# A change to a kernel

A Trainium2 kernel in Tile. Each change is traced through the code before it is run; then its result is given, and at the end why.

## The inputs

From the reference program:

~~~python
D_MODEL = 1024
BATCH = 1
SEQ = 512
DEPTH = 2
N_META = 16
DN_HEADS = 4
DN_DK = 128
DN_DV = 128
DN_KEY = DN_HEADS * DN_DK
DN_VAL = DN_HEADS * DN_DV
CONV_W = 4
CHUNK = 64
SA_HEADS = 8
SA_DH = 64
SA_W = SA_HEADS * SA_DH
IDX_HEADS = 8
IDX_DH = 64
K_MAX = 256
Q_BLOCK = 128
ROPE_THETA = 10000.0
MIX_W = DN_VAL + SA_W
N_GROUPS = 4
EXP_PER_GROUP = 8
N_EXPERTS = N_GROUPS * EXP_PER_GROUP
TOP_K_IN_GROUP = 2
D_EXPERT = 256
DEEPNORM_ALPHA = (2.0 * DEPTH) ** 0.25
DEEPNORM_BETA = (8.0 * DEPTH) ** -0.25
SPLIT_SIZES = (DN_KEY, DN_KEY, DN_VAL, DN_VAL, DN_HEADS, DN_HEADS,
               SA_W, SA_W, SA_W, IDX_HEADS * IDX_DH, IDX_DH, IDX_HEADS)
SPLIT_POINTS = tuple(int(s) for s in np.cumsum(SPLIT_SIZES)[:-1])
D_IN_PROJ = int(sum(SPLIT_SIZES))
VALUE_COLS = (2, 8)
kernel_name = 'hybrid_deltanet_dsa_hmoe'
F32 = jnp.float32
_drawn_inputs = setup_inputs
def setup_inputs(seed: int = 0) -> dict:
    key = jax.random.key(seed)
    ks = jax.random.split(key, 20)
    nrm = lambda k, shape, s: jax.random.normal(k, shape, F32) * s
    d_sc = D_MODEL ** -0.5
    col_scale = np.concatenate([np.full((s,), DEEPNORM_BETA if i in VALUE_COLS else 1.0, np.float32)
                                for i, s in enumerate(SPLIT_SIZES)])
    dt = jnp.exp(jax.random.uniform(ks[5], (DEPTH, DN_HEADS), F32, math.log(1e-3), math.log(1e-1)))
    return {
        'x': nrm(ks[0], (BATCH, SEQ, D_MODEL), 1.0),
        'meta_tokens': nrm(ks[1], (N_META, D_MODEL), 1.0),
        'w_in': nrm(ks[2], (DEPTH, D_MODEL, D_IN_PROJ), d_sc) * jnp.asarray(col_scale),
        'conv_w': nrm(ks[3], (DEPTH, CONV_W, 2 * DN_KEY + DN_VAL), CONV_W ** -0.5),
        'a_log': jnp.log(jax.random.uniform(ks[4], (DEPTH, DN_HEADS), F32, 1.0, 16.0)),
        'dt_bias': dt + jnp.log(-jnp.expm1(-dt)),
        'dn_norm_g': 1.0 + nrm(ks[6], (DEPTH, DN_DV), 0.02),
        'w_out': nrm(ks[7], (DEPTH, MIX_W, D_MODEL), MIX_W ** -0.5 * DEEPNORM_BETA),
        'ln1_g': 1.0 + nrm(ks[8], (DEPTH, D_MODEL), 0.02),
        'ln1_b': nrm(ks[9], (DEPTH, D_MODEL), 0.02),
        'w_grp': nrm(ks[10], (DEPTH, D_MODEL, N_GROUPS), d_sc),
        'b_grp': nrm(ks[11], (DEPTH, N_GROUPS), 0.01),
        'w_rtr': nrm(ks[12], (DEPTH, D_MODEL, N_EXPERTS), d_sc),
        'b_rtr': nrm(ks[13], (DEPTH, N_EXPERTS), 0.01),
        'w1': nrm(ks[14], (DEPTH, N_EXPERTS, D_MODEL, D_EXPERT), d_sc),
        'w3': nrm(ks[15], (DEPTH, N_EXPERTS, D_MODEL, D_EXPERT), d_sc),
        'w2': nrm(ks[16], (DEPTH, N_EXPERTS, D_EXPERT, D_MODEL), D_EXPERT ** -0.5 * DEEPNORM_BETA),
        'ln2_g': 1.0 + nrm(ks[17], (DEPTH, D_MODEL), 0.02),
        'ln2_b': nrm(ks[18], (DEPTH, D_MODEL), 0.02),
    }
def setup_inputs(seed=0):
    import zlib
    import numpy as np
    out = dict(_drawn_inputs(seed))
    spreads = {}
    factors = {'dn_norm_g': 8.0, 'b_grp': 5.812, 'b_rtr': 6.286}
    for name, (base, spread) in spreads.items():
        noise = np.random.default_rng([zlib.crc32(name.encode()), seed]).standard_normal(out[name].shape)
        drawn = base * np.exp(spread * noise) if base else spread * noise
        out[name] = __import__('jax').numpy.asarray(drawn.astype(out[name].dtype))
    for name, factor in factors.items():
        out[name] = (out[name] * factor).astype(out[name].dtype)
    return out
~~~

## The kernel

This version passes the check below. Parts that the changes do not touch are left out, as marked.

~~~python
import contextlib
import itertools
import math
from contextlib import ExitStack
import concourse.bass as bass
import concourse.tile as tile
from concourse import mybir
from concourse.bass import ds
from concourse._compat import with_exitstack
F32 = mybir.dt.float32
F32R = mybir.dt.float32r
BF = mybir.dt.bfloat16
I32 = mybir.dt.int32
AF = mybir.ActivationFunctionType
OP = mybir.AluOpType
# ... lines 16 to 18 left out
P = 128
T = 528
NT = 5
OFF = [0, 16, 144, 272, 400]
CNT = [16, 128, 128, 128, 128]
D = 1024
KT = 8
HALF = 264
DEPTH = 2
MISC = 116
ALPHA = (2.0 * DEPTH) ** 0.25
TKB = 1536.0
NEG = -1e30
GONE = -3e38
# ... lines 33 to 39 stand in the diff
C_TK = C_TOK + 5
C_REV = C_TK + 20
C_ST = C_REV + 32
C_TH = C_ST + 128
N_CST = C_TH + 8
def _mm(nc, out, lhsT, rhs, start=True, stop=True):
    return nc.tensor.matmul(out, lhsT=lhsT, rhs=rhs, start=start, stop=stop)
@with_exitstack
def trunk(ctx, tc, a, out, dbg=None, depth=DEPTH, stop=None):
# ... lines 49 to 55 left out
    wpool = ctx.enter_context(tc.tile_pool(name="weights", bufs=3))
    tpool = ctx.enter_context(tc.tile_pool(name="temps", bufs=8))
    mpool = ctx.enter_context(tc.tile_pool(name="mats", bufs=2))
    spool = ctx.enter_context(tc.tile_pool(name="small", bufs=2))
# ... lines 60 to 64 left out
    def unit(name, dt=F32):
        return upool.tile([P, 4 * T], dt, name=name, tag="u")
    def temp(name, tag="t"):
        return tpool.tile([P, T + 3], F32, name=name, tag=tag, bufs={"t": 5, "r": 2}[tag])
# ... lines 69 to 75 left out
    def warm(n):
        p = po_("warm")
        for _ in range(n):
# ... lines 79 to 83 left out
    def rotary():
        ru = unit("ru")
# ... lines 86 to 88 left out
    def residual():
        hu = [unit(f"hu{j}") for j in range(2)]
        return [h0] + [hu[(t - 1) // 2][:, (t - 1) % 2 * D:(t - 1) % 2 * D + D] for t in range(1, NT)], hu
    def fetch(h, src, tiles=range(1, NT)):
# ... lines 93 to 113 left out
    def bcast(src, l, n, name, pool=spool):
# ... lines 115 to 117 left out
    def row_bcast(t):
        for j in range(2):
            c = slice(512 * j, 512 * j + 512)
            p = pa("lnp")
            _mm(nc, p, ones[0:1], t[0:1, c])
            nc.scalar.copy(t[:, c], p)
    def row_quarters(dst, norm, l):
        for q in range(4):
            src = a["lnq"][l, norm, q:q + 1]
            nc.sync.dma_start(dst[32 * q:32 * q + 32, 0:D // 2],
                              bass.AP(tensor=src.tensor, offset=src.offset, ap=[[0, 32], [1, D // 2]]))
    def rpow(dst, src, expo, w, n=P):
        return nc.gpsimd.tensor_tensor(dst, src, expo[:n, :w], op=OP.pow)
    def transposed(t, emit):
        n = CNT[t]
        for j in range(2):
            p = (pa, pb)[j]("tp")
            for k in range(4):
                ins = nc.tensor.transpose(p[:, k * P:k * P + n], h[t][:n, (4 * j + k) * P:(4 * j + k + 1) * P],
                                          ident[:n, :n])
            emit(j, p.rearrange("p (k c) -> p k c", k=4)[:, :, :n])
        return ins
    def split(hi, lo, src, lo_engine):
        return nc.scalar.copy(hi, src), lo_engine.tensor_tensor(lo, src, hi, op=OP.subtract)
    def transposed_h(tiles, hh, hl):
        last = []
        for t in tiles:
            def emit(j, p, t=t):
                sl = (slice(None), slice(None), slice(OFF[t], OFF[t] + CNT[t]))
                hi = hh[j].rearrange("p (k c) -> p k c", k=4)[sl]
                lo = hl[j].rearrange("p (k c) -> p k c", k=4)[sl]
                last[:] = split(hi, lo, p, nc.vector)
            last.insert(0, transposed(t, emit))
        return last
    def transposed_meta(hh, hl):
        p = pa("tpm")
        for c in range(2):
            ins = nc.tensor.transpose(p[:, c * P:(c + 1) * P], mq[:, c * P:(c + 1) * P], ident)
        src = p[:, 0:2 * P].rearrange("p (c q r) -> p q c r", c=2, q=4)
        for j in range(2):
            hi, lo = (x[j].rearrange("p (q c t) -> p q c t", q=2, c=2)[:, :, :, 0:16] for x in (hh, hl))
            last = split(hi, lo, src[:, 2 * j:2 * j + 2, :, 0:16], nc.vector)
        return [ins, *last]
    def split_units():
        return [[unit(f"h{w}{j}", F32R) for j in range(2)] for w in "hl"]
    def weights(l, ct, m=P, src="w_in", extra=None):
        raw = wpool.tile([P, D], F32, name="wr", tag="wl", bufs=4)[:, :KT * m]
        nc.sync.dma_start(raw, a[src][l, ct][:, :KT * m])
        if extra is not None:
# ... lines 167 to 173 stand in the diff
        nc.sync.dma_start(gw, a["w_r"][l])
        lcol = spool.tile([P, 2, KT], F32, name="lcol")
        nc.sync.dma_start(lcol, a["ln1_c"][l])
        ng = spool.tile([P, 1], F32, name="ng")
        nc.sync.dma_start(ng, a["ng"][l])
        return gw, lcol, ng, bcast(a["alog"], l, 4, "alog"), bcast(a["dtb"], l, 4, "dtb"), bcast(a["b_r"], l, 36, "br")
    def scaled_router(dst, gw, lcol):
        nc.gpsimd.tensor_tensor(dst, gw, lcol[:, 0, :, None].to_broadcast([P, KT, 36]), op=OP.mult)
    def channel_sums(gw, lcol):
        part = spool.tile([P, 2, 36], F32, name="part", bufs=1)
        nc.vector.tensor_scalar(part[:, 1, :], gw[:, 0, :], lcol[:, 1, 0:1], None, op0=OP.mult)
        for k in range(1, KT):
# ... lines 186 to 191 left out
    def behind_marks():
        stack = contextlib.ExitStack()
        for ins in marks:
            stack.enter_context(tc.issue_after(ins.ins))
# ... lines 196 to 206 left out
    held = [None, None]
    for l in range(depth):
# ... lines 209 to 215 left out
        tiles_q = range(NT) if l + 1 < DEPTH else range(1, NT)
        q0 = OFF[tiles_q[0]]
        rows = T - q0
# ... lines 219 to 221 left out
        def clear_rows(i):
            if i == 0:
                cleared[:] = [unit("zr")[:, 0:zw // 2]]
# ... lines 225 to 228 left out
        cw = spool.tile([P, 48], F32, name="cw", bufs=1)
        nc.sync.dma_start(cw, a["conv"][l])
        wts, loaded = {}, []
        def load_part(pair, j, queue=nc.sync):
            w = unit(f"we{j}")
            src = (a["w13"][l, j] if j < 4 else a["w2"][l, j - 4])[2 * pair:2 * pair + 2]
            loaded[:] = [queue.dma_start(w[:, 0:2048].rearrange("p (e c) -> p e c", e=2), src.rearrange("e p c -> p e c"))]
            wts.setdefault(pair, []).append([w[:, 1024 * c:1024 * c + 1024] for c in range(2)])
# ... lines 237 to 239 left out
        def project(ct, evac, m=P, src="w_in", x=(hh, hl), c0=0, between=None, w=None):
            hi, lo = w or weights(l, ct, m, src)
            w = (T - c0) // 2
            for half in range(2):
                p = pa("pj")[:m, :w]
                cols = slice(c0 + half * w, c0 + (half + 1) * w)
                for wt, i in ((hi, 0), (hi, 1), (lo, 0)):
                    for k in range(KT):
                        xs = slice((k % 4) * T + cols.start, (k % 4) * T + cols.stop)
                        _mm(nc, p, wt[:, k * m:(k + 1) * m], x[i][k // 4][:, xs], start=(wt is hi and i == 0 and k == 0),
                            stop=(wt is lo and k == KT - 1))
                evac(cols, p)
                if half == 0 and between:
                    between()
        def project_to(ct, dst, scale=1.0, m=P, **kw):
            def evac(cols, p):
                nc.scalar.activation(dst[:m, cols], p, AF.Copy, scale=scale)
            project(ct, evac, m, **kw)
        def apply_rope(dst, raw, eng, m=P, c0=0):
            sw = temp("sw")
            for b in range(0, m, 64):
                nc.sync.dma_start(sw[b:b + 32, c0:T], raw[b + 32:b + 64, c0:T])
                nc.sync.dma_start(sw[b + 32:b + 64, c0:T], raw[b:b + 32, c0:T])
            d = dst[:m, c0:]
            nc.gpsimd.tensor_tensor(sw[:m, c0:T], sw[:m, c0:T], rope[:m, 1, c0:], op=OP.mult)
            eng.tensor_tensor(d, raw[:m, c0:T], rope[:m, 0, c0:], op=OP.mult)
            eng.tensor_tensor(d, d, sw[:m, c0:T], op=OP.add)
# ... lines 267 to 270 left out
        kx = unit("kx", F32R)
# ... lines 272 to 279 left out
        sm = spool.tile([P, NT, MISC - 64], F32, name="sm", bufs=1)
# ... lines 281 to 296 left out
        at = sm[:, :, 12:16].rearrange("p t h -> p h t")
        G = 4 * NT
# ... lines 299 to 303 left out
        nc.scalar.activation(beta, bt, AF.Tanh, scale=0.5)
        nc.vector.tensor_scalar(beta, beta, 0.5, 0.5, op0=OP.mult, op1=OP.add)
        xa = gate("xa")
        nc.vector.tensor_tensor(xa, at, hb(dtb), op=OP.add)
        ea = gate("ea")
        nc.scalar.activation(ea, xa, AF.Abs)
        nc.scalar.activation(ea, ea, AF.Exp, scale=-1.0)
# ... lines 311 to 328 left out
        with tc.issue_after(soft.ins):
# ... lines 330 to 334 left out
        split(*gr, g, nc.vector)
        gf = g.rearrange("p h t -> p (h t)")
        p = pb("gcp")
        _mm(nc, p[:, 0:G], tri, gf)
        _mm(nc, p[:, 32:32 + G], ones, gf)
# ... lines 340 to 344 left out
        nc.vector.tensor_copy(gc.rearrange("p h t -> p (h t)"), p[:, 0:G])
        ekd = gate("ekd")
        nc.vector.tensor_tensor(ekd.rearrange("p h t -> p (h t)"), p[:, 32:32 + G], gc.rearrange("p h t -> p (h t)"),
                                op=OP.subtract)
        nc.scalar.activation(ekd, ekd, AF.Exp)
        egl = gate("egl")
        nc.scalar.activation(egl.rearrange("p h t -> p (h t)"), p[:, 32:32 + G], AF.Exp)
        egc = gate("egc")
        nc.scalar.activation(egc, gc, AF.Exp)
        scores = unit("scores")
        scratch = scores[:, 1344:]
        soff = (None, 0, 144, 416, 816)
        def stacked(dst, src):
            for c in range(2):
                s, o = slice(64 * c, 64 * c + 64), slice(64 - 64 * c, 128 - 64 * c)
                nc.scalar.copy(dst[c][s], src[s])
                nc.vector.tensor_tensor(dst[c][o], src[s], dst[c][s], op=OP.subtract)
        def index_queries(j):
            raw = temp("raw")
            project_to(28 + j, raw, 0.125, c0=16)
            apply_rope(raw[:, :T], raw, nc.vector, c0=16)
            stacked(qi, raw[:, 16:T])
        def key_tiles(w):
            return ((0, w),) if w <= 512 else ((0, HALF), (HALF, w))
        def index_scores(j):
            for t in range(1, NT):
                w, o = OFF[t] + P, OFF[t]
                sc = scores[:, soff[t]:soff[t] + w]
                for c in range(2):
# ... lines 374 to 380 left out
                    if hd == 0:
                        nc.scalar.activation(sc, r, AF.Copy, scale=wi[:, t, 0:1])
# ... lines 383 to 388 left out
        def select_keys(t):
            w, o = OFF[t] + P, OFF[t]
# ... lines 391 to 398 left out
        zt = unit("zt")
# ... lines 400 to 402 left out
        def blocks(x, n=4):
            return x.rearrange("p (t c) -> p t c", t=n)
        def heads_in(hd):
            dn = unit("dn")
            for part in (1, 0, 2):
                cin = temp("cin")
                nc.gpsimd.memset(cin[:, 0:3], 0.0)
# ... lines 410 to 416 stand in the diff
                th = cin[:, :T]
                nc.scalar.activation(th, dst, AF.Tanh)
                nc.vector.scalar_tensor_tensor(dst, th, 1.0, dst, op0=OP.add, op1=OP.mult)
            return dn
        def gate_in(hd):
            zth = temp("zth")
            zs = zt[:, hd * T:(hd + 1) * T]
            def evac_z(s, p):
                nc.scalar.activation(zth[:, s], p, AF.Tanh, scale=0.5)
                nc.scalar.activation(zs[:, s], p, AF.Copy, scale=hng)
            project(12 + hd, evac_z, c0=q0)
            nc.vector.scalar_tensor_tensor(zs[:, q0:], zth[:, q0:T], 1.0, zs[:, q0:], op0=OP.add, op1=OP.mult)
        class Head:
            pass
        def square(src, dst):
            junk = mpool.tile([P, P], F32, name="junk", bufs=1)
            nc.scalar.activation(junk[:src.shape[0]], src, AF.Square, accum_out=dst)
        def prepare(hd, dn, LT, dq):
# ... lines 435 to 437 left out
            dk = unit("dk")
# ... lines 439 to 447 left out
            for t in range(1, NT):
                nc.tensor.transpose(pk[:, (t - 1) * P:t * P], k[:, OFF[t]:OFF[t] + P], ident)
# ... lines 450 to 460 left out
            for t in range(1, NT):
                s = slice((t - 1) * P, t * P)
                nc.scalar.activation(H.kg[:, s], pk[:, s], AF.Copy, scale=egc[:, hd, t:t + 1])
# ... lines 464 to 469 left out
            for t in range(1, NT):
                s = slice((t - 1) * P, t * P)
                nc.vector.scalar_tensor_tensor(dec[:, s], p[:, s], gc[:, hd, t:t + 1], maskd,
                                               op0=OP.subtract, op1=OP.add)
# ... lines 474 to 477 left out
            for t in range(1, NT):
                ks = k[:, OFF[t]:OFF[t] + P]
                _mm(nc, p[:, (t - 1) * P:t * P], ks, ks)
            for t in range(1, NT):
                s = slice((t - 1) * P, t * P)
# ... lines 483 to 493 left out
            nc.vector.scalar_tensor_tensor(H.dec0, p[:16, 0:16], gc[:16, hd, 0:1], maskd[:16, :16],
                                           op0=OP.subtract, op1=OP.add)
# ... lines 496 to 499 left out
            nc.scalar.activation(H.kd0, p[:16, 64:192], AF.Copy, scale=Bc[:16, 2, 0:1])
            nc.scalar.activation(H.vn0, p[:16, 192:320], AF.Copy, scale=nk[:16, 0:1])
            return H
        def prepare_rest(H, nq_):
            q, k, v, rk, nk = H.q, H.k, H.v, H.rk, H.nk
            p = pc("qkp")
            for t in range(1, NT):
                _mm(nc, p[:, (t - 1) * P:t * P], k[:, OFF[t]:OFF[t] + P], q[:, OFF[t]:OFF[t] + P])
            for t in range(1, NT):
                s = slice((t - 1) * P, t * P)
# ... lines 510 to 512 left out
            for t in range(1, NT):
                nc.tensor.transpose(p[:, (t - 1) * P:t * P], v[:, OFF[t]:OFF[t] + P], ident)
# ... lines 515 to 631 left out
        def recur(Hs, full, wT, qc):
# ... lines 633 to 643 left out
            for t in range(NT):
# ... lines 645 to 659 left out
                for i, H in enumerate(Hs):
# ... lines 661 to 672 left out
                    if t in tiles_q:
                        p = pc("op")
                        if t:
                            _mm(nc, p[:, 0:P], H.qe[:, s], So, start=True, stop=False)
                            _mm(nc, p[:, 0:P], H.AT[:, s], H.vnew, start=False, stop=True)
                            dst = H.qe[:, s]
                        else:
                            _mm(nc, p[:16, 0:P], H.AT0, H.vnew[:16])
                            dst = H.o0 = H.m[:16, 320:448]
                        square(p[:n, 0:P], ss[:n, hd % 2, t:t + 1])
                        nc.scalar.copy(dst, p[:n, 0:P])
                if t in tiles_q:
# ... lines 685 to 692 left out
        def finish(Hs):
            for H in Hs:
                hd = H.hd
                p = pc("otp")
                for t in tiles_q:
                    n, o = CNT[t], OFF[t]
# ... lines 699 to 709 left out
        def delta_in(hd):
            with ExitStack() as behind:
                if l and hd == 0:
                    for i in held:
                        behind.enter_context(tc.issue_after(i.ins))
                heads[hd] = heads_in(hd)
        def delta_prepare(pair):
            lx = unit("lx")
            LT, full = lx[:, 0:8 * P], lx[:, 8 * P:16 * P]
            dq = unit("dq")
            Hs = [prepare(2 * pair + i, heads.pop(2 * pair + i), LT[:, i * C4:(i + 1) * C4], dq) for i in range(2)]
# ... lines 721 to 730 left out
        def delta_finish(pair):
            finish(pairs.pop(pair)[0])
# ... lines 733 to 738 left out
        def att_queries(j):
            if j == 0:
                att["q"] = unit("qT")
            raw = temp("raw")
            project_to(16 + j, raw, -0.125, c0=q0)
            apply_rope(att["q"][:, j * T:(j + 1) * T], raw, nc.gpsimd, c0=q0)
        def att_keys(j):
            if j == 0:
                att["k"] = [unit(f"sk{c}", F32R) for c in range(2)]
            raw = temp("raw")
            project_to(20 + j, raw)
            apply_rope(raw[:, :T], raw, nc.gpsimd)
            stacked([k_[:, j * T:(j + 1) * T] for k_ in att["k"]], raw[:, :T])
        def att_values(j):
            if j == 0:
                att["v"] = unit("vk")[:, :2048].rearrange("p (t c) -> p t c", t=4), temp("vm"), temp("vmb")
                nc.gpsimd.memset(att["v"][2], 0.0)
            vk, vm, vmb = att["v"]
            raw = temp("raw")
            project_to(24 + j, raw)
# ... lines 759 to 765 stand in the diff
        chunks = [(t, i) for t in tiles_q for i in range(2)]
        parts = []
        def halves_of_queries(ci):
            return att["qs"][:, ci % 2 * 2 * T:ci % 2 * 2 * T + 1024].rearrange("p (x j c) -> p x j c", x=4, j=2)
        def query_parts(ci):
            if ci < len(chunks):
                t, i = chunks[ci]
                n, o = CNT[t], OFF[t]
                v = halves_of_queries(ci)
                src = att["q"].rearrange("p (j c) -> p j c", j=4)[:, 2 * i:2 * i + 2, o:o + n]
                for c in range(2):
                    s = slice(64 * c, 64 * c + 64)
                    nc.gpsimd.tensor_copy(v[s, c, :, :n], src[s])
                    nc.vector.tensor_copy(v[64 - 64 * c:128 - 64 * c, c, :, :n], src[s])
                    nc.gpsimd.tensor_tensor(v[s, 2 + c, :, :n], src[s], v[s, c, :, :n], op=OP.subtract)
                parts.append(v)
        def attend(t):
            if t not in tiles_q:
                return
            sk, (vk, vm, vmb) = att["k"], att["v"]
            if t == tiles_q[0]:
# ... lines 787 to 789 left out
                att["o"], att["qs"] = unit("so"), unit("qs", F32R)
                for ci in range(2):
                    v = halves_of_queries(ci)
# ... lines 793 to 796 left out
            n, o = CNT[t], OFF[t]
# ... lines 798 to 803 left out
            for hd in range(8):
# ... lines 805 to 808 left out
                if hd % 4 == 0:
                    query_parts(2 * tiles_q.index(t) + hd // 4 + 1)
                    qs = parts.pop(0)
                c = hd % 2
                for c0, c1 in key_tiles(w):
                    s, k_ = slice(c0, c1), slice(pair * T + c0, pair * T + c1)
# ... lines 815 to 822 left out
                nc.scalar.activation(lg, lg, AF.Exp, bias=st[:n, 0:1], scale=-1.0, accum_out=sums_[:n, 0, hd:hd + 1])
                nc.vector.tensor_copy(pm[:n, hd * 16:hd * 16 + 16], lg[:, 0:16])
                if t:
                    p = pa("ptp")
                    for tk in range(1, t + 1):
                        nc.tensor.transpose(p[:, (tk - 1) * P:tk * P], lg[:, OFF[tk]:OFF[tk] + P], ident)
                    pt = temp("pt")
                    (nc.scalar.copy if hd % 4 else nc.vector.tensor_copy)(pt[:, :t * P], p[:, :t * P])
                    pts.append(pt)
                if t and hd % 2:
                    for tk in range(1, t + 1):
                        for c, pt in enumerate(pts):
                            nc.tensor.matmul(po[64 * c:64 * c + 64, pair * P:pair * P + P],
                                             lhsT=vk[:, tk - 1, (hd - 1 + c) * 64:(hd + c) * 64], rhs=pt[:, (tk - 1) * P:tk * P],
# ... lines 837 to 858 left out
        mh = [unit(f"mh{j}", F32R) for j in range(2)]
        ml = [unit(f"ml{j}", F32R) for j in range(2)]
        for j, src in ((0, zt), (1, so)):
            for k in range(4):
                s = slice(k * T + q0, (k + 1) * T)
                split(mh[j][:, s], ml[j][:, s], src[:, s], nc.vector if k % 2 or j else nc.gpsimd)
# ... lines 865 to 901 left out
        for ct in range(KT):
            mo = mos[ct] = temp("mo")
            def evac(cols, p, mo=mo):
# ... lines 905 to 930 left out
        mv = spool.tile([P, NT, 2], F32, name="mv", bufs=1)
# ... lines 932 to 995 left out
        key, above = rt(32), rt(32)
# ... lines 997 to 999 left out
        nc.vector.scalar_tensor_tensor(key, above, 64.0, key, op0=OP.mult, op1=OP.add)
# ... lines 1001 to 1044 left out
        tki = spool.tile([P, 16], F32, name="tki", bufs=1)
# ... lines 1046 to 1057 left out
        def gather(pair):
            xe = wpool.tile([P, D], F32, name="xe", tag="wl", bufs=4)
            nc.gpsimd.memset(xe, 0.0)
            ins = nc.gpsimd.indirect_dma_start(
                out=xe[:, :], out_offset=None, in_=hs[:, :],
                in_offset=bass.IndirectOffsetOnAxis(ap=gix[:, pair:pair + 1], axis=0),
                bounds_check=T - q0 - 1, oob_is_err=False)
            return xe, ins
        xes = []
        for pair in range(2):
            xe, gathered = gather(pair)
            xes.append(xe)
        with tc.issue_after(gathered.ins):
            load_part(2, 3, nc.gpsimd)
        with tc.issue_after(listed.ins):
            ge = rt(4)
            nc.vector.tensor_tensor(ge, gl, over(gm, 4), op=OP.subtract)
# ... lines 1075 to 1077 left out
            nc.vector.tensor_tensor(e2, m8[:, :, 1], m8[:, :, 0], op=OP.subtract)
# ... lines 1079 to 1085 left out
        def gate_table():
            gb = spool.tile([P, 3, 2, NT], BF, name="gb", bufs=1)
            rest = spool.tile([P, 2, NT], F32, name="grest", bufs=1)
            for j in range(3):
                src = rest if j else gates
                nc.vector.tensor_copy(gb[:, j, :, :nq], src[:, :, :nq])
                if j < 2:
                    nc.vector.tensor_tensor(rest[:, :, :nq], src[:, :, :nq], gb[:, j, :, :nq], op=OP.subtract)
# ... lines 1094 to 1107 left out
            nc.vector.scalar_tensor_tensor(dest, p[:, 48:64], float(rows), tki, op0=OP.mult, op1=OP.add)
# ... lines 1109 to 1111 left out
        with tc.issue_after(listed.ins):
# ... lines 1113 to 1122 left out
        def expert_hidden(xT, ws):
# ... lines 1124 to 1126 left out
            for k in range(KT):
                for c in cs:
                    fed = _mm(nc, p1[64 * c:64 * c + 64], xT[:, k, 64 * c:64 * c + 64],
                              ws[k // 2][c][:, k % 2 * 512:k % 2 * 512 + 512], start=(k == 0), stop=(k == KT - 1))
            hid = mpool.tile([P, 2 * P], F32, name="hid", tag="vnew")[:n]
            nc.scalar.activation(hid, p1[:n, 0:2 * P], AF.Tanh, scale=0.5)
            nc.vector.scalar_tensor_tensor(hid, hid, 1.0, p1[:n, 0:2 * P], op0=OP.add, op1=OP.mult)
            nc.vector.scalar_tensor_tensor(hid, hid, 0.5, p1[:n, 2 * P:4 * P], op0=OP.mult, op1=OP.mult)
            return hid, fed
        def expert_out(hid, ws):
# ... lines 1137 to 1142 left out
            nc.scalar.copy(hidT[:, 0:2 * n], p2[:, 0:2 * n])
            p3 = [bank("yp2") for bank in (po_, pa)]
            for j in range(2):
                for f in range(2):
                    for c in cs:
                        fed = _mm(nc, p3[j][64 * c:64 * c + 64], hidT[:, f * n + 64 * c:f * n + 64 * c + 64],
                                  ws[j][c][:, 512 * f:512 * f + 512], start=(f == 0), stop=(f == 1))
            return p3, fed
        def gated(p3, gate, yh, yl, n=P):
            for j in range(2):
                p = p3[j][:n]
                done = nc.scalar.activation(yh[j][:n], p, AF.Copy, scale=gate[:n])
                nc.vector.scalar_tensor_tensor(yl[j][:n], p, gate[:n], yh[j][:n], op0=OP.mult, op1=OP.subtract)
            return done
        def gated_rows(p3, gate, y):
            done = nc.scalar.activation(y[:, 0:512], p3[0], AF.Copy, scale=gate)
# ... lines 1159 to 1165 stand in the diff
            return [tpool.tile([P, T + 3], F32R, name=name, tag=tag, bufs=5)[:, 0:512] for j in range(2)]
        def transpose_rows(xe, xT):
            for j in range(2):
                p = pb("xtq")
                for k in range(4):
                    nc.tensor.transpose(p[:, k * P:(k + 1) * P], xe[:, (4 * j + k) * P:(4 * j + k + 1) * P], ident)
                for k in range(4):
                    kk, src = 4 * j + k, p[:, k * P:(k + 1) * P]
                    g_, b_ = lcol[:, 0, kk:kk + 1], lcol[:, 1, kk:kk + 1]
                    if k % 4 == 3:
                        last = nc.vector.tensor_scalar(xT[:, kk, :], src, g_, b_, op0=OP.mult, op1=OP.add)
# ... lines 1177 to 1208 stand in the diff
            for t in tiles:
                x, g_, b_ = (mq, lnq[:, 0:D // 4], lnq[:, D // 4:D // 2]) if t == 0 else (h[t], *rowed["gb"])
                nc.vector.scalar_tensor_tensor(x, x, ALPHA, g_, op0=OP.mult, op1=OP.mult)
                nc.vector.scalar_tensor_tensor(x, b_, ALPHA, x, op0=OP.mult, op1=OP.add)
        def fetch_rows():
            for t in norder:
                o = OFF[t] - q0
                if t:
                    merged[t] = unit(f"yr{t}")
                    for i in range(2):
                        nc.sync.dma_start(merged[t][:, i * D:(i + 1) * D], ytab[i * rows + o:i * rows + o + P, :])
                else:
                    merged[t] = lnwq[:, 6 * D // 4:2 * D]
                    for i in range(2):
                        for q in range(4):
                            nc.sync.dma_start(merged[t][32 * q:32 * q + 16, i * D // 4:(i + 1) * D // 4],
                                                ytab[i * rows:i * rows + 16, q * D // 4:(q + 1) * D // 4])
        def merge_rows(t):
            x, w = (h[t], D) if t else (mq, D // 4)
            for i in range(2):
                nc.vector.tensor_tensor(x, x, merged[t][:, i * w:(i + 1) * w], op=OP.add)
        for pair in range(16):
            if pair == 8 and l + 1 < depth:
                with tc.issue_after(loaded[0].ins):
                    begun = begin(l + 1)
            if pair == 2:
                lnu = unit("lnu")
                rowed["gb"] = [lnu[:, i * D:(i + 1) * D] for i in range(2)]
                for r, nm in zip(rowed["gb"], ("_g", "_b")):
                    nc.sync.dma_start(r[0:1], a["ln1" + nm][l:l + 1])
            xe = xes.pop(0)
            xT = wpool.tile([P, KT, P], F32, name="xT", tag="wl", bufs=4)
# ... lines 1241 to 1262 stand in the diff
            if pair == 4:
                with tc.issue_after(fed.ins):
                    for r in rowed["gb"]:
# ... lines 1266 to 1273 stand in the diff
                done = gated_rows(p3, gate, yw)
                nc.gpsimd.indirect_dma_start(
# ... lines 1276 to 1290 stand in the diff
        ttab = dpool.tile([1024 + P, 1], I32, name=f"ttab{l}")
        wtab = dpool.tile([1024 + P, 1], F32, name=f"wtab{l}")
        etab = dpool.tile([16, 64], I32, name=f"etab{l}")
        with tc.If(n_extra > 0):
            ov = unit("ov")
            area[:] = [ov[:, 0:T], 0]
            none = spool.tile([P, 9], I32, name="none", bufs=1)
# ... lines 1298 to 1304 left out
            ci = 0
            for s in (1, 2, 4, 8, 16):
                nc.vector.tensor_copy(cum[1 - ci][:, :s], cum[ci][:, :s])
                nc.vector.tensor_tensor(cum[1 - ci][:, s:32], cum[ci][:, s:32], cum[ci][:, :32 - s], op=OP.add)
                ci = 1 - ci
            sb = cum[1 - ci][:, :32]
            blk = ov[:, 3 * T:3 * T + 512].rearrange("p (a b) -> p a b", a=16)
            nc.vector.tensor_tensor(blk, cum[ci][:, None, :32].to_broadcast([P, 16, 32]),
# ... lines 1313 to 1319 left out
            nc.vector.tensor_tensor(sb, cum[ci][:, :32], nb, op=OP.subtract)
            toki = spool.tile([P, NT], I32, name="toki", bufs=1)
            nc.vector.tensor_scalar(toki, cst[:, C_TOK:C_TOK + NT], -float(q0), None, op0=OP.add)
            for i in range(2):
                tmp, first, slot, low = rt(32), rt(), rt(), rt()
                nc.vector.tensor_tensor(tmp, O[i], sb[:, None, :].to_broadcast([P, nq, 32]), op=OP.mult)
                nc.vector.tensor_reduce(first, tmp, axis=AX.X, op=OP.add)
                nc.vector.scalar_tensor_tensor(slot, first, 64.0, rank[:, i, :nq], op0=OP.mult, op1=OP.add)
# ... lines 1328 to 1331 left out
                for t in tiles_q:
# ... lines 1333 to 1337 left out
            with tc.For_i(0, n_extra, 1) as b:
# ... lines 1339 to 1346 left out
                tf = spool.tile([P, 1], F32, name="tf", bufs=1)
                nc.vector.tensor_copy(tf, ti)
                gi = spool.tile([P, 1], I32, name="gi", bufs=1)
                nc.vector.tensor_copy(gi, tf)
                xe = wpool.tile([P, D], F32, name="xeo", tag="wl", bufs=4)
                nc.gpsimd.memset(xe, 0.0)
                nc.gpsimd.indirect_dma_start(
                    out=xe[:, :], out_offset=None, in_=hs[:, :],
                    in_offset=bass.IndirectOffsetOnAxis(ap=gi[:, 0:1], axis=0),
                    bounds_check=T - q0 - 1, oob_is_err=False)
                xT = wpool.tile([P, KT, P], F32, name="xTo", tag="wl", bufs=4)
                transpose_rows(xe, xT)
                w = [unit(f"wo{j}")[:, 0:2048] for j in range(3)]
                for j in range(3):
                    src = a["w13"][l, 2 * j:2 * j + 2, ds(e, 1)] if j < 2 else a["w2"][l, :, ds(e, 1)]
                    nc.sync.dma_start(w[j].rearrange("p (j o c) -> p j o c", j=2, o=1), src.rearrange("j o p c -> p j o c"))
                wo = [[x[:, 1024 * j:1024 * j + 1024]] for x in w for j in range(2)]
                p3 = expert_out(expert_hidden(xT, wo[:4])[0], wo[4:])[0]
                yw = unit("ywo", F32R)
# ... lines 1366 to 1375 stand in the diff
            nxt = split_units()
            tables = rotary()
            spill = dpool.tile([512, D], F32, name=f"spill{l}")
        modes = {}
        def block(t):
            if t == 0:
                return mq, lnwq[:, 0:D // 4], lnwq[:, D // 4:D // 2], lnwq[:, D:5 * D // 4]
            return h[t], lnw[:, 0:D], lnw[:, D:2 * D], merged[t][:, 0:D]
        def norm_stats(t, evac, mode):
            modes[t] = mode
# ... lines 1386 to 1394 stand in the diff
                    _mm(nc, p[32 * q:32 * q + 32, 0:1], fold, parts)
                return p[:, 0:1]
            if t:
                nc.vector.tensor_scalar(mv[:, t, 0:1], sums[:, t, 0:1], sums[:, t, 1:2], -1.0 / D, op0=OP.add, op1=OP.mult)
            else:
                nc.vector.tensor_scalar(mv[:, t, 0:1], total(sums[:, 0, 0:1]), -1.0 / D, None, op0=OP.mult)
            held[0] = nc.scalar.activation(junk[:, 0:D if t else D // 4], x, AF.Square, bias=mv[:, t, 0:1], accum_out=ssq[:, c])
# ... lines 1402 to 1404 left out
            if mode == "f":
                nc.vector.scalar_tensor_tensor(sc, x, mv[:, t, 0:1], g_, op0=OP.add, op1=OP.mult)
            else:
                nc.vector.tensor_tensor(nmr[:, c], mv[:, t, 0:1], rs[:, c], op=OP.mult)
        def norm(t):
            o, c = OFF[t], slice(t, t + 1)
            x, g_, b_, sc = block(t)
            if modes[t] == "f":
                nc.vector.scalar_tensor_tensor(x, sc, rs[:, c], b_, op0=OP.mult, op1=OP.add)
            else:
                if modes[t][0] == "a":
                    nc.scalar.activation(sc, x, AF.Identity, bias=nmr[:, c], scale=rs[:, c])
# ... lines 1417 to 1419 left out
                engines[0].tensor_tensor(sc, sc, g_, op=OP.mult)
                engines[1].tensor_tensor(x, sc, b_, op=OP.add)
            if l == DEPTH - 1:
# ... lines 1423 to 1436 left out
        if "h2" in dbg and l == depth - 1:
            for t in tiles_q:
                if t:
                    nc.sync.dma_start(dbg["h2"][OFF[t]:OFF[t] + CNT[t]], h[t][:CNT[t]])
# ... lines 1441 to 1443 left out
def _consts():
# ... lines 1445 to 1455 left out
    for t in range(NT):
        c[:, C_TOK + t] = OFF[t] + i
    c[:, C_ST:C_ST + P] = i[:, None] < i[None, :]
    c[:, C_TH:C_TH + 8] = 64 * np.arange(1, 9)
    for l in range(DEPTH):
        tok = np.maximum(c[:, C_TOK:C_TOK + NT] - (16 if l + 1 == DEPTH else 0), 0)
# ... lines 1462 to 1468 left out
    cos, sin = np.cos(ang).T, np.sin(ang).T.copy()
# ... lines 1470 to 1473 left out
def pack(x, meta_tokens, w_in, conv_w, a_log, dt_bias, dn_norm_g, w_out, ln1_g, ln1_b,
# ... lines 1475 to 1482 left out
    main = main.reshape(2, KT, P, 32, P).transpose(0, 3, 2, 1, 4).reshape(2, 32, P, D)
    rest = np.concatenate([col[n] for n in ("ik", "iw", "db", "da")] + [w_grp, w_rtr], 2)
    rest = rest.reshape(2, KT, P, MISC).transpose(0, 2, 1, 3).reshape(2, 1, P, KT * MISC)
    rest = np.concatenate([rest, np.zeros((2, 1, P, D - KT * MISC), np.float32)], 3)
    w13 = np.stack([w1.reshape(2, 32, 4, 2, P, 256), w3.reshape(2, 32, 4, 2, P, 256)], 5)
    return {
# ... lines 1489 to 1492 left out
        "w_out": ac(w_out.reshape(2, KT, P, KT, P).transpose(0, 3, 2, 1, 4).reshape(2, KT, P, D)),
# ... lines 1494 to 1516 left out
~~~

## The check

Each version is built for the chip and then run in the instruction-level simulator with its race detector on. The run must end, and the outputs must be finite and agree with the reference within bounds. A version can fail by a data race, a semaphore race, a deadlock, NaN or inf, wrong values, a read of memory that it has not written, or a refusal by the build. The simulator fills memory that was never written with NaN and refuses most reads of bytes that still belong to an earlier tile. Tile gives a tile its slot at its first write; tiles of one tag take their slots in the order in which the code first writes them, while other ready work may be reordered; a deadlock over slots is found when the kernel is built.

## Change 1, to the kernel above

~~~diff
--- before.py
+++ after.py
@@ -33,7 +33,7 @@
 NORM = "s1tf s2tf s0tf n2 n1 n0 s3epvp t1 n3 s4tf t0 t2 n4"
 NORM_LAST = "s1tapp n1 s3ef s2tf n2 s4ef n3 n4"
 ORDER = ("X0 H1 H0 P0 C0 I0 X1 H2 C1 X2 X3 C2 R0 Z0 C3 H3 q0 S1 Z1 q1 S2 P1 q2 S3 k0 q3 k1 Z3 k2 I1 k3 E0 Z2 v0 R1 v1 v2 v3 A0 S4 A1 A2 E1 A3 A4").split()
-SENT = 12
+SENT = 14
 C_ID, C_TRI, C_MD, C_MC, C_M16, C_EO = 0, 128, 256, 384, 512, 544
 C_IOTA = C_EO + 2
 C_TOK = C_IOTA + 64
@@ -167,7 +167,11 @@
             scaled_router(raw.rearrange("p (k m) -> p k m", k=KT)[:, :, m - 36:], *extra)
         hi = wpool.tile([P, D], F32R, name="wh", tag="wh", bufs=2)
         lo = wpool.tile([P, D], F32R, name="wl", tag="wl", bufs=4)
-        split(hi[:, :KT * m], lo[:, :KT * m], raw, nc.vector if src == "w_out" and ct % 2 else nc.gpsimd)
+        nc.scalar.copy(hi[:, :KT * m], raw)
+        eng, n = (nc.vector, 1) if src == "w_out" and ct % 2 else (nc.gpsimd, 4)
+        for i in range(n):
+            c = slice(i * KT * m // n, (i + 1) * KT * m // n)
+            eng.tensor_tensor(lo[:, c], raw[:, c], hi[:, c], op=OP.subtract)
         return hi, lo
     def begin(l):
         gw = spool.tile([P, KT, 36], F32, name="gw", bufs=1)
@@ -410,7 +414,7 @@
                 project_to(part * 4 + hd, cin[:, 3:], 0.5)
                 dst = dn[:, part * T:(part + 1) * T]
                 ci = (part * 4 + hd) * 4
-                nc.gpsimd.tensor_scalar(dst, cin[:, 0:T], cw[:, ci:ci + 1], None, op0=OP.mult)
+                nc.scalar.activation(dst, cin[:, 0:T], AF.Copy, scale=cw[:, ci:ci + 1])
                 for j in range(1, 4):
                     nc.vector.scalar_tensor_tensor(dst, cin[:, j:j + T], cw[:, ci + j:ci + j + 1], dst,
                                                    op0=OP.mult, op1=OP.add)
@@ -759,7 +763,7 @@
             p = pb("vtp")
             for t in range(1, NT):
                 nc.tensor.transpose(p[:, (t - 1) * P:t * P], raw[:, OFF[t]:OFF[t] + P], ident)
-            nc.vector.tensor_copy(vk[:, :, j * P:(j + 1) * P], p.rearrange("p (t c) -> p t c", t=4))
+            nc.scalar.copy(vk[:, :, j * P:(j + 1) * P], p.rearrange("p (t c) -> p t c", t=4))
             p = pb("vtm")
             nc.tensor.transpose(p[:16, :P], raw[:, 0:16], ident)
             nc.scalar.copy(vm[:16, j * P:(j + 1) * P], p[:16, :P])
@@ -1159,7 +1163,7 @@
             nc.vector.tensor_scalar(y[:, 512:D], p3[1], gate, None, op0=OP.mult)
             return done
         def slots(toks, tag="r"):
-            G = tpool.tile([P, T + 3], F32R, name="G", tag=tag, bufs=2)
+            G = tpool.tile([P, T + 3], F32R, name="G", tag=tag, bufs={"t": 5, "r": 2}[tag])
             nc.gpsimd.tensor_scalar(G[:, 0:T - q0], tid[:, 0:T - q0], toks, None, op0=OP.is_equal)
             return G
         def halves(name, tag):
@@ -1177,32 +1181,34 @@
                     else:
                         nc.scalar.activation(xT[:, kk, :], src, AF.Identity, bias=b_, scale=g_)
             return last
-        def combine(t, j, G, yh, yl, last=None):
+        def combine(t, j, sets, last=None):
             p = pc("cmb")
+            first = True
             if t:
                 x = h[t][:, j * 512:(j + 1) * 512]
-                g_ = G[:, OFF[t] - q0:OFF[t] - q0 + P]
                 if last == "e":
                     _mm(nc, p, ident, x, start=True, stop=False)
-                _mm(nc, p, g_, yh[j], start=last != "e", stop=False)
-                _mm(nc, p, g_, yl[j], start=False, stop=True)
+                    first = False
+                for G, yh, yl in sets:
+                    for y in (yh, yl):
+                        _mm(nc, p, G[:, OFF[t] - q0:OFF[t] - q0 + P], y[j], start=first, stop=(G is sets[-1][0] and y is yl))
+                        first = False
             else:
                 x, p = mq, p[:, 0:D // 4]
-                for y in (yh, yl):
-                    for q in range(4):
-                        _mm(nc, p[32 * q:32 * q + 32], G[:, 0:32].bitcast(F32),
-                            y[q // 2][:, q % 2 * 256:q % 2 * 256 + 256].bitcast(F32), start=(y is yh), stop=(y is yl))
+                for G, yh, yl in sets:
+                    for y in (yh, yl):
+                        for q in range(4):
+                            _mm(nc, p[32 * q:32 * q + 32], G[:, 0:32].bitcast(F32),
+                                y[q // 2][:, q % 2 * 256:q % 2 * 256 + 256].bitcast(F32), start=first,
+                                stop=(G is sets[-1][0] and y is yl))
+                        first = False
             if last == "e":
                 nc.scalar.activation(x, p, AF.Copy, accum_out=sums[:, t, j:j + 1])
             elif last:
                 nc.vector.tensor_tensor_reduce(x, x, p, 1.0, 0.0, OP.add, OP.add, sums[:, t, j:j + 1])
             else:
                 nc.vector.tensor_tensor(x, x, p, op=OP.add)
-        todo = []
-        def advance(k):
-            for _ in range(min(k, len(todo))):
-                combine(*todo.pop(0))
-        rowed, merged = {}, {}
+        rowed, merged, late = {}, {}, []
         norm_steps = (NORM_LAST if l + 1 == DEPTH else NORM).split()
         norder = [int(x[1]) for x in norm_steps if x[0] == "s"]
         def rescale(tiles):
@@ -1241,22 +1247,24 @@
             transpose_rows(xe, xT)
             if pair < 14:
                 xes.append(gather(pair + 2)[0])
-            yw = wpool.tile([P, D], F32 if pair < SENT else F32R, name="yw", tag="wh", bufs=2)
+            yw = (wpool.tile([P, D], F32, name="yw", tag="wh", bufs=2) if pair < SENT else unit("yw", F32R))
             load_pair(pair)
             if pair == 15:
                 lnw = unit("lnw")
                 if 0 in tiles_q:
                     lnwq = unit("lnwq")
+                    nc.gpsimd.memset(lnwq[:, 6 * D // 4:2 * D], 0.0)
+                fetch_rows()
+                if 0 in tiles_q:
                     row_quarters(lnwq, 1, l)
-                    nc.gpsimd.memset(lnwq[:, 6 * D // 4:2 * D], 0.0)
                 for i, nm in enumerate(("_g", "_b")):
                     src = a["ln2" + nm]
                     nc.sync.dma_start(lnw[:, i * D:(i + 1) * D],
                                       bass.AP(tensor=src.tensor, offset=src.offset + l * D, ap=[[0, P], [1, D]]))
-                fetch_rows()
+                with tc.issue_after(fed.ins):
+                    for t in norder[:2]:
+                        merge_rows(t)
             ws = wts.pop(pair)
-            if pair == 15 and l + 1 == DEPTH:
-                advance(10)
             hid, fed = expert_hidden(xT, ws[:4])
             if pair == 0:
                 gate_table()
@@ -1266,8 +1274,10 @@
                         row_bcast(r)
             if pair in (5, 6):
                 rescale(torder[:3] if pair == 5 else torder[3:])
-            with tc.issue_after(fed.ins):
-                advance(5)
+            if pair == 15:
+                with tc.issue_after(fed.ins):
+                    for t in norder[2:]:
+                        merge_rows(t)
             p3, fed = expert_out(hid, ws[4:])
             gate = gtab[:, pair:pair + 1]
             if pair < SENT:
@@ -1276,15 +1286,9 @@
                     out=ytab[:, :], out_offset=bass.IndirectOffsetOnAxis(ap=dest[:, pair:pair + 1], axis=0),
                     in_=yw[:, :], in_offset=None, bounds_check=2 * rows - 1, oob_is_err=False)
                 continue
-            yh = [yw[:, 0:512], yw[:, 512:D]]
-            yl = halves("yl", "t")
+            yh, yl = ([yw[:, i + 512 * j:i + 512 * j + 512] for j in range(2)] for i in (0, D))
             done = gated(p3, gate, yh, yl)
-            with tc.issue_after(fed.ins):
-                advance(10)
-            G = slots(tki[:, pair:pair + 1])
-            last_pair = (G, yh, yl)
-            if pair < 15:
-                todo += [(t, j, G, yh, yl) for t in tiles_q for j in range(2 if t else 1)]
+            late.append((slots(tki[:, pair:pair + 1]), yh, yl))
         if l + 1 < depth:
             with tc.issue_after(done.ins):
                 begun += (weights(l + 1, 32, MISC, extra=begun[:2]),)
@@ -1366,10 +1370,10 @@
                 yh = [yw[:, 0:512], yw[:, 512:D]]
                 yl = halves("ylo", "t")
                 gated(p3, gt, yh, yl, 64)
-                G = slots(tf)
+                G = slots(tf, "t")
                 for t in torder:
                     for j in range(2 if t else 1):
-                        combine(t, j, G[:64], [x[:64] for x in yh], [x[:64] for x in yl])
+                        combine(t, j, [(G[:64], [x[:64] for x in yh], [x[:64] for x in yl])])
         sums = spool.tile([P, NT, 2], F32, name="sums", bufs=1)
         ssq = spool.tile([P, NT], F32, name="ssq", bufs=1)
         if l + 1 < depth:
@@ -1386,9 +1390,8 @@
             c = slice(t, t + 1)
             x, g_, b_, sc = block(t)
             junk = merged[t][:, D:2 * D] if t else merged[t]
-            merge_rows(t)
             for j in range(2 if t else 1):
-                combine(t, j, *last_pair, evac)
+                combine(t, j, late, evac)
             def total(parts):
                 p = pb("fold")
                 for q in range(4):
~~~

### Trace

1. The hunks, in order.
 - `SENT` goes from 12 to 14, so pairs 12 and 13 scatter to `ytab`.
 - `weights` replaces `split` by a scalar copy and one or four subtracts, on tags `wh` and `wl`.
 - The first conv tap moves from gpsimd to scalar.
 - The copy from PSUM bank `vtp` to `vk` moves from vector to scalar.
 - `slots` takes its bufs from its tag.
 - `combine` takes a list `sets`; `todo` and `advance` go, and `late` comes.
 - For pairs 14 and 15, `yw` is a unit of tag "u". `fetch_rows` moves up, and `merge_rows` moves from `norm_stats` into pair 15.
 - The overflow `G` goes to tag "t" and calls `combine` with a one-entry list.
 - `norm_stats` combines all of `late`.

2. `weights`: `nc.scalar.copy(hi[:, :KT * m], raw)` writes all of `hi` before any subtract in the code. With m=128, KT*m=1024 and the four slices are 0:256, 256:512, 512:768 and 768:1024. With m=116, 928 gives 0:232, 232:464, 464:696 and 696:928. For odd `w_out` tiles n=1 and the slice is 0:1024. Any m gives 8m, divisible by 4, so `lo` is fully written. GpSimd touches SBUF only. Closed.

3. Conv: `nc.scalar.activation(dst, cin[:, 0:T], AF.Copy, scale=cw[:, ci:ci + 1])` reads columns 0:528. Columns 0:3 come from the memset and 3:531 from `project_to`. The largest `ci` is 11*4=44, and j reaches 47 in the 48-column `cw`. The Trainium skill's ScalarE page allows a per-partition scale pointer. `dst` is then read by the three vector taps, a tracked dependency.

4. `vk`: ScalarE may read PSUM. The output `vk[:, :, j*P:(j+1)*P]` is [128,4,128], equal to the rearranged bank of 512 columns. GpSimd, which has no PSUM port, is not involved. Closed.

5. `yw` layout: `[yw[:, i + 512 * j:i + 512 * j + 512] ...] for i in (0, D)` gives `yh` = 0:512 and 512:1024, and `yl` = 1024:1536 and 1536:2048. A unit has 2112 columns. `gated` writes all four before `combine` reads them. They are F32R, as `G` is, so the matmul operand types agree.

6. `combine`, t≥1, mode "e": `ident` starts, then G14·yh14, G14·yl14, G15·yh15 and G15·yl15, with stop only on the last. In another mode G14·yh14 has start=True and all later ones False. For t=0, start=first holds for all four q of the first y, because `first = False` follows the q loop. Does one q's start erase another's bits? The outputs are partitions 32q to 32q+31, and the Trainium skill's PSUM page makes the zero region bank × quadrant, so each start clears only its own quadrant. Then yl14, yh15 and yl15 accumulate. In the overflow call, `sets[-1][0]` is the same object as the loop's `G`, so stop falls on `yl`.

7. Is any contribution lost or counted twice? Pairs 0 to 13 take `continue` after the scatter; 14 and 15 enter `late`, emptied per layer. The scatter for pair 13 uses `dest[:, 13:14]`, and `dest` is computed from the sixteen columns `p[:, 48:64]`. Rows of `ytab` belonging to pairs 14 and 15 must be zero; the clearing is in left-out lines. Pairs 12 to 15 already left rows unscattered, and raising `SENT` only reduces that set. `late` is not consumed in the overflow but by every `norm_stats(t)`, once per tile.

8. `fetch_rows` at pair 15: the scatter of pair 13 is issued two trips earlier, and both sides go through the DRAM tensor `ytab`, which Tile orders. For t=0 the memset of `lnwq[:, 1536:2048]` now precedes the DMA into the same region, and `row_quarters` fills 0:512, which is disjoint. The merged widths are 256 each, inside 512.

9. `merge_rows` needs `rescale` first: it runs at pairs 5 and 6, the merges at 15. Tiles `norder[:2]` and `norder[2:]` cover every s-step once: 1,2 then 0,3,4 in layer 0, and 1,3 then 2,4 in layer 1. `junk` overwrites `merged[t][:, D:2*D]` only in `norm_stats`, after the merge. The `ident` term then reads the merged `x`. `issue_after(fed.ins)` names a TensorE matmul while the merges are vector instructions, so it adds no edge and no cycle.

10. Tag "r": G14 and G15 are both held until the norms. Is there a third holder? Before, G15 was held as `last_pair` while the overflow's `G` took "r", so two free slots were already needed. The overflow `G` now takes "t": `ylo` two, `tid` and this one make four of five, where the earlier code held `yl` two, `ylo` two and `tid`. No cycle follows.

11. Tag "u": its count is left out. Pair 15 of layer 0 holds six weight units, hu 2, yw14, lnwq, yr 4 and lnw, which is 15, and then yw15. Pair 14's weights free on work coded earlier. yw15 is first written after `expert_hidden`, when four weight units of pair 15 are free, so it does not add to that peak. The extra unit over before at the peak is yw14. The overflow needs ov, wo 3 and ywo beside hu 2, lnw, lnwq, yr 4 and yw 2: 15, against 13 before. `nxt` and the rotary unit beside the ten held units also give 15. The attention phase holds, over parts of it, hh/hl 4, kx, zt, qT, sk 2, vk, so and qs, plus the rotary, scores and delta units. The pool is therefore about this large, but the exact margin cannot be formed.

12. `wh` for yw: pairs below 14 use F32 only and are scattered, and each `gated_rows` writes 0:1024, all that the DMA reads. No printed use of `advance`, `todo` or `last_pair` remains.

13. Weighed: arithmetic, coverage, flags and ordering all close. The riskiest new access is the long hold of two `yw` units and two `G` tiles until the norms. The `G` tiles close by the two "r" slots and the overflow's `slots(tf, "t")`; the units rest on a pool count that is not printed, leaving deadlock as the residual risk. The forecast is a pass.

Verdict before the run: it passes the check (chance of passing: 77 in 100).

### Result

The version passed the check. It also gave the right result on a Trainium2 chip.

## Why change 1 passed

A near version deadlocked:

~~~text
DeadlockException: Deadlock detected!
Tile mv_13132 (needed by I-13135, InstMemset from kernel.py::938) is waiting for a slot of tag 'mv' (without tag= or offset=, a tile's tag is its name) of pool 'small' (bufs=1); all of that tag's slots are held by mv_5759.
Tile sm_7846 (needed by I-7847, InstMemset from kernel.py::285) is waiting for a slot of tag 'sm' (without tag= or offset=, a tile's tag is its name) of pool 'small' (bufs=1); all of that tag's slots are held by kept_5803.
Tile G_7537 (needed by I-7339, BassTileConditionalBlock from kernel.py::1298) is waiting for a slot of tag 'r' of pool 'temps' (bufs=2); all of that tag's slots are held by G_7211, G_7324.
[cut]
~~~

From that version to this one:

~~~diff
--- before.py
+++ after.py
@@ -1164,5 +1164,5 @@
             return done
         def slots(toks, tag="r"):
-            G = tpool.tile([P, T + 3], F32R, name="G", tag=tag, bufs=2)
+            G = tpool.tile([P, T + 3], F32R, name="G", tag=tag, bufs={"t": 5, "r": 2}[tag])
             nc.gpsimd.tensor_scalar(G[:, 0:T - q0], tid[:, 0:T - q0], toks, None, op0=OP.is_equal)
             return G
@@ -1371,5 +1371,5 @@
                 yl = halves("ylo", "t")
                 gated(p3, gt, yh, yl, 64)
-                G = slots(tf)
+                G = slots(tf, "t")
                 for t in torder:
                     for j in range(2 if t else 1):
~~~

The place that could most easily break is tag "r" of pool "temps", which has two slots. `late.append((slots(tki[:, pair:pair + 1]), yh, yl))` now makes a `G` for each of pairs 14 and 15. Both are read last by `combine(t, j, late, evac)` in `norm_stats`, which the code writes after `with tc.If(n_extra > 0):`.

The near version's `G = slots(tf)` asked for a third "r" slot inside that conditional block. Its message shows this: `G_7537`, needed by the `BassTileConditionalBlock` I-7339, waits while `G_7211` and `G_7324` hold both slots. These two are likely the tiles of pairs 14 and 15. Their last readers accumulate into `h[t]` or `mq` after the block has done so, which closes the cycle. The `mv` and `sm` lines are likely waits behind it.

`slots(tf, "t")` puts the overflow `G` among the five "t" slots, with the two `ylo` tiles. `bufs={"t": 5, "r": 2}[tag]` gives that tag its proper count.

The kernel before the change kept only pair 15's `G`, in `last_pair`, across the block, because `advance(10)` had used up pair 14's combines; one "r" slot was left. The rule comes from the message and the code: a slot whose last reader stands behind the requester cannot serve it.

The trace in hindsight. The forecast was right. Step 10 decided it: it counted two `G` tiles held until the norms and closed the third holder with tag "t", and its four of five recounts.

Step 3 is false in "j reaches 47": `j` ends at 3, and `ci + j` reaches 47, inside the 48 columns.

Step 11 rested on left-out lines: the size of tag "u" is not printed, and "about this large" was a guess. Its sums of 15 and 13 recount. The result settles that doubt, since the build found slots for every unit. Step 7 left the clearing of `ytab` to unseen lines; the passing values fit it, on the simulator and on the chip.

To carry over. When a change keeps tiles of one tag alive past a conditional block that takes a tile of the same tag, count the held tiles plus the block's own against that tag's `bufs`.
